# A change to a kernel

A Trainium2 kernel in Tile. Each change is traced through the code before it is run; then its result is given, and at the end why.

## The inputs

From the reference program:

~~~python
D_MODEL = 1024
BATCH = 1
SEQ = 512
DEPTH = 2
HEAD_DIM = 64
GROUP_HEADS = 4
GROUP_WIDTH = GROUP_HEADS * HEAD_DIM
N_GROUPS = 4
MIX_WIDTH = N_GROUPS * GROUP_WIDTH
BLOCK = 128
NEG_INF = -1e30
FOX_H = GROUP_HEADS
FOX_BIAS_INIT = 3.0
MLA_H = GROUP_HEADS
MLA_Q_RANK = D_MODEL // 4
MLA_KV_RANK = D_MODEL // 8
MLA_NOPE = HEAD_DIM
MLA_ROPE = HEAD_DIM // 2
MLA_V = HEAD_DIM
ROPE_THETA = 10000.0
SB_H = GROUP_HEADS
SWA_H = GROUP_HEADS
SWA_KV_H = 2
WINDOW = 128
D_FF = ((8 * D_MODEL + 767) // 768) * 256
ALPHA = (2.0 * DEPTH) ** 0.25
BETA = (8.0 * DEPTH) ** -0.25
SPLIT_SIZES = (
    FOX_H * HEAD_DIM, FOX_H * HEAD_DIM, FOX_H * HEAD_DIM, FOX_H,
    MLA_Q_RANK, MLA_KV_RANK, MLA_ROPE,
    SB_H * HEAD_DIM, SB_H * HEAD_DIM, SB_H * HEAD_DIM,
    SWA_H * HEAD_DIM, SWA_KV_H * HEAD_DIM, SWA_KV_H * HEAD_DIM,
)
IN_WIDTH = sum(SPLIT_SIZES)
MIX_WIDTH_2 = D_MODEL
DA_WIDTH = MIX_WIDTH_2 // 2
SC_WIDTH = MIX_WIDTH_2 // 4
DA_HEAD_DIM = 64
Q_BLOCK = 128
def setup_inputs(seed=0):
    out = dict(first_inputs(seed))
    for name, value in second_inputs(seed + 1).items():
        if name != "x":
            out[name + "_2"] = value
    return out
def setup_inputs(seed=0):
    import zlib
    import numpy as np
    out = dict(_drawn_inputs(seed))
    spreads = {}
    factors = {'fox_b_f': 26.392,
     'mla_g_q': 8.0,
     'mla_g_kv': 4.183,
     'swa_sinks': 3.68,
     'mix_g': 2.832,
     'ffn1_norm_2': 4.28,
     'lam_k1_2': 5.857,
     'lam_k2_2': 8.0,
     'subln_gain_2': 20.45,
     'lru_conv_b_2': 13.626,
     'lru_ba_2': 170.939,
     'lru_bx_2': 64.0,
     'ffn2_norm_2': 6.345,
     'final_norm_2': 21.102,
     'mix_norm_2': 3.077,
     'lru_wa_2': 3.109}
    for name, (base, spread) in spreads.items():
        noise = np.random.default_rng([zlib.crc32(name.encode()), seed]).standard_normal(out[name].shape)
        drawn = base * np.exp(spread * noise) if base else spread * noise
        out[name] = __import__('jax').numpy.asarray(drawn.astype(out[name].dtype))
    for name, factor in factors.items():
        out[name] = (out[name] * factor).astype(out[name].dtype)
    return out
~~~

## The kernel

This version passes the check below. Parts that the changes do not touch are left out, as marked.

~~~python
import math
from contextlib import ExitStack
import numpy as np
import concourse.bass as bass
import concourse.tile as tile
from concourse import mybir
from concourse._compat import with_exitstack
F32 = mybir.dt.float32
F32R = mybir.dt.float32r
BF16 = mybir.dt.bfloat16
I32 = mybir.dt.int32
AF = mybir.ActivationFunctionType
ALU = mybir.AluOpType
AX = mybir.AxisListType
P = 128
S = 512
D = 1024
ND = D // P
# ... lines 19 to 23 left out
NEG = -1e30
# ... lines 25 to 30 left out
def _constants():
# ... lines 32 to 36 left out
    anti = np.ascontiguousarray(ident[::-1])
# ... lines 38 to 40 left out
    alibi = np.where(band[:, None, :], -slopes[None, :, None] * dist[:, None, :], NEG).astype(np.float32)
# ... lines 42 to 44 left out
    cos, sin = np.cos(ang).T, np.sin(ang).T
    c32 = np.concatenate([cos, cos], 0)
    s32 = np.concatenate([-sin, sin], 0)
    sc = np.float32(96.0 ** -0.5)
    rope = np.concatenate([c32, s32, c32 * sc, s32 * sc], 0).astype(np.float32)
    sel = np.zeros((P, 4, P), np.float32)
    for h in range(4):
        sel[64 + h, h] = 1.0
        sel[96 + h, h] = 1.0
# ... lines 54 to 65 left out
    return {"c_causal": causal, "c_strict": strict, "c_ident": ident, "c_anti": anti,
            "c_alibi": alibi, "c_rope": rope, "c_sel": sel, "c_gate": gate, "c_oh": oh,
            "c_t5m": np.ascontiguousarray(t5m)}
@with_exitstack
def model_kernel(ctx: ExitStack, tc: tile.TileContext, A: dict, out: bass.AP, n1=DEPTH, n2=DEPTH):
    nc = tc.nc
    V, T, SC, G = nc.vector, nc.tensor, nc.scalar, nc.gpsimd
    gp = ctx.enter_context(tc.tile_pool(name="gp", bufs=1))
    wp = ctx.enter_context(tc.tile_pool(name="wp", bufs=1))
    tp = ctx.enter_context(tc.tile_pool(name="tp", bufs=1))
    sp = ctx.enter_context(tc.tile_pool(name="sp", bufs=3))
# ... lines 77 to 86 stand in the diff
        return pp.tile([P, 512], F32, tag="pv", bufs=1, name=name)
    def tmp(name="tmp"):
        return tp.tile([P, 512], F32, tag="tmp", bufs=6, name=name)
    pend = []
    def tick(us, run=False):
        for p in pend:
            p[0] -= us
        while run and pend and pend[0][0] <= 0:
            pend.pop(0)[1]()
    def later(us, fn, after=False):
        last = max([p[0] for p in pend], default=0.0)
        pend.append([last + us if after else max(us, last), fn])
    def flush():
        while pend:
            pend.pop(0)[1]()
    gp.tile([P, 96], F32, name="lead")
    sp.tile([P, 40], F32, name="foot", bufs=1)
    X = gp.tile([P, ND, S], F32, name="X")
    XH = gp.tile([P, ND, S], F32R, name="XH")
    XL = gp.tile([P, ND, S], F32R, name="XL")
# ... lines 107 to 111 left out
    def wchunk(w, r0, nkt, c0, ncol, split=True, parts=1, place=None):
        raw = wp.tile([P, 1056], F32, tag="raw", bufs=3, name="raw")
# ... lines 114 to 117 left out
        hv, lv = place if place is not None else wsplit(nkt, ncol)
        if place is None:
            SC.copy(hv, rv)
        for i in range(0, nkt, nkt // parts):
            ks = slice(i, i + nkt // parts)
            if place is not None:
                SC.copy(hv[:, ks], rv[:, ks])
            V.tensor_sub(lv[:, ks], rv[:, ks], hv[:, ks].bitcast(F32))
        return hv, lv
    def wsplit(nkt, ncol):
        hi = wp.tile([P, 1024], F32R, tag="whi", bufs=4, name="whi")
# ... lines 129 to 131 left out
    def mm3(ps, wh, wl, xh, xl, start, stop, us):
        T.matmul(ps, wh, xh, start=start, stop=False)
        T.matmul(ps, wh, xl, start=False, stop=False)
        T.matmul(ps, wl, xh, start=False, stop=stop)
        tick(us, True)
# ... lines 137 to 147 left out
    def rsqrt(ve, n, out=None):
# ... lines 149 to 156 left out
        for i in range(3):
            V.tensor_mul(q, y, y)
            V.tensor_mul(q, q, hv)
            V.scalar_tensor_tensor(y if i < 2 or out is None else out, q, 1.5, y, op0=ALU.add, op1=ALU.mult)
        return y if out is None else out
# ... lines 162 to 176 left out
        ps = pvt("wake")
# ... lines 178 to 227 left out
    identb = gp.tile([P, P], BF16, name="identb")
    masks = {nm: gp.tile([P, P], BF16, name=nm) for nm in ("c_causal", "c_strict")}
    def load_masks(ap_):
        raws = [ap_.tile([P, 512], F32, tag="PT", bufs=2, name="mraw")[:, :P] for _ in masks]
        for nm, raw in zip(masks, raws):
            G.dma_start(raw, A[nm])
        V.tensor_copy(identb, ident)
        for nm, raw in zip(masks, raws):
# ... lines 236 to 265 left out
    class Norm1:
# ... lines 267 to 271 left out
        def pair(self, q, ps):
            if q == 0:
                with tc.high_priority(offset=PRIO):
                    for t in range(2):
                        V.scalar_tensor_tensor(X[:, t], X[:, t], ALPHA, ps[t], op0=ALU.mult, op1=ALU.add)
                    V.tensor_add(SA, X[:, 0], X[:, 1])
                def stats():
                    st = pvt("st")
                    tok_sums(st, 0, SA, range(NB), qcol)
                    m0 = sp.tile([P, NB], F32, tag="m0", name="m0")
                    self.m0 = m0
                    def bc():
                        bp = sct()
                        for j in range(NB):
                            bcast(bp[:, j * P:(j + 1) * P], m0[:, j:j + 1])
                            tick(0.11)
                        with tc.high_priority(offset=PRIO):
                            for t in (2, 3, 0, 1, 4, 5, 6, 7):
                                if t < 2:
                                    V.tensor_sub(X[:, t], X[:, t], bp)
                                    self.square(t)
                                else:
                                    V.scalar_tensor_tensor(X[:, t], X[:, t], ALPHA, bp,
                                                           op0=ALU.mult, op1=ALU.subtract)
                                if t == 3 and self.then is not None:
                                    self.then()
                    with tc.high_priority(offset=PRIO):
                        V.tensor_copy(m0, st[:, :NB])
                    later(1.0, bc)
                later(2.0, stats)
                return
            for m in range(2):
                t = 2 * q + m
                V.tensor_add(X[:, t], X[:, t], ps[m])
                G.tensor_add(SA, SA, X[:, t])
                self.square(t)
        def bank(self, hh, t0, bank):
# ... lines 309 to 317 left out
        def half(self, hh, banks):
# ... lines 319 to 324 left out
            def stats():
# ... lines 326 to 328 left out
                with tc.high_priority(offset=PRIO):
                    nm = sp.tile([P, 2], F32, tag="nmean", name="nmean")
# ... lines 331 to 373 left out
            if hh and self.nxt is not None:
                later(0.0, self.rest)
    def out_pairs(w, nkt, hview, consume, qs):
        for q in qs:
            pq = [mmt("o"), mmt("o")]
            for k0 in range(0, nkt, 4):
                n = min(4, nkt - k0)
                wh, wl = wchunk(w, k0 * P, n, q * 256, 256)
                for m in range(2):
                    c = slice(m * P, (m + 1) * P)
# ... lines 384 to 387 left out
    def out_halves(w, nkt, hview, consume, qs, bank=None, ahead=False):
        want = [(q, k0) for q in qs for k0 in range(0, nkt, 4)]
        got = {}
        if ahead:
            got = {(q, k0): wchunk(w, k0 * P, 4, q * 256, 256) for q, k0 in want}
            return lambda: halves(nkt, hview, consume, qs, bank, w, want, got)
        halves(nkt, hview, consume, qs, bank, w, want, got)
    def halves(nkt, hview, consume, qs, bank, w, want, got):
        for hh in range(2):
            hs = slice(hh * HALF, (hh + 1) * HALF)
            banks = {q: mmt("oh") for q in qs}
# ... lines 399 to 401 left out
            seen = {q: 0 for q in qs}
            for q, k0 in order:
# ... lines 404 to 407 left out
                for m in range(2):
                    c = slice(m * P, (m + 1) * P)
                    for k in range(n):
                        hi, lo = hview(k0 + k)
                        first = seen[q] == 0
                        seen[q] += 1
                        mm3(banks[q][:, m * HALF:(m + 1) * HALF], wh[:, k, c], wl[:, k, c], hi[:, hs], lo[:, hs],
                            first, seen[q] == 2 * nkt, MH)
                if bank is not None and seen[q] == 2 * nkt:
                    bank(hh, 2 * q, banks[q])
            flush()
            consume(hh, [(2 * q, banks[q]) for q in qs])
    def half_units(units, between=None):
        res = []
        for hh in range(2):
            if hh:
                flush()
                if between is not None:
                    between()
            hs = slice(hh * HALF, (hh + 1) * HALF)
            banks = [mmt("hg"), mmt("hg")]
            for k in range(ND):
                for u in range(2):
                    wh, wl = units[u][k // 4]
                    for m in range(2):
                        c = slice(m * P, (m + 1) * P)
                        mm3(banks[u][:, m * HALF:(m + 1) * HALF], wh[:, k % 4, c], wl[:, k % 4, c],
                            XH[:, k, hs], XL[:, k, hs], k == 0 and m == 0, k == ND - 1 and m == 1, MH)
            res.append(banks)
        return res
    def half_group(w0, c0, w1, c1):
        ch = []
        for k0 in (0, 4):
            ch.append((wchunk(w0, k0 * P, 4, c0, 256, parts=PARTS), wchunk(w1, k0 * P, 4, c1, 256, parts=PARTS)))
        return half_units(list(zip(*ch)))
    def g_unit(w, c0, evac, ncol=256, bank=mmt, ch=None, parts=1):
        if ch is None:
            ch = [wchunk(w, k0 * P, 4, c0, ncol, parts=parts) for k0 in (0, 4)]
        yield from g_chunks(ch, evac, ncol, bank)
# ... lines 447 to 462 stand in the diff
                T.matmul(ps, XH[:, k, js], wh[:, k % 4], start=(k == 0), stop=False)
# ... lines 464 to 471 stand in the diff
    class Fill:
        def __init__(self, gens):
            self.gens, self.done, self.last, self.credit = list(gens), 0, 1000, 0.0
        def pull(self, last=1000):
            while self.gens and self.done < last:
                try:
                    return next(self.gens[0])
                except StopIteration:
                    self.gens.pop(0)
                    self.done += 1
            return None
        def fill(self, us):
            self.credit += us
            while self.credit > 0:
                c = self.pull(self.last)
                if c is None:
                    self.credit = 0
                    return
                self.credit -= c
# ... lines 491 to 496 stand in the diff
            HL = [fp.tile([P, 2, S], F32R, name=f"hl{p}") for p in range(NPAIR)]
            def evac(g, u, hi, lo, bcv, shape):
                def v(ap):
                    return ap.rearrange("p (m s) -> p m s", m=2) if shape == 2 else ap
                if bcv is not None:
                    gs, us = tmp("gs"), tmp("us")
                    V.tensor_mul(v(gs), v(g), bcv)
                    V.tensor_mul(v(us), v(u), bcv)
                    SC.activation(gs, gs, AF.Silu)
                    V.tensor_mul(us, gs, us)
                    h = us
                else:
                    gs, h = tmp("gs"), tmp("h")
                    SC.activation(gs, g, AF.Silu)
                    V.tensor_mul(h, gs, u)
                SC.copy(hi, v(h))
                V.tensor_sub(lo, v(h), hi.bitcast(F32))
            gnext = []
            for p in range(NPAIR):
                if p == 4 and mid is not None:
                    mid()
                if p == 0 and first_half:
                    if res is None:
                        res = half_group(gate, 0, up, 0)
                    if box is not None:
                        rms_later(box, 1.0)
                        drain(g_unit(gate, 256, lambda m, ps: gnext.append(ps), bank=sct))
                        flush()
                    for hh in range(2):
                        hs = slice(hh * HALF, (hh + 1) * HALF)
                        bcv = None
                        if box is not None:
                            bcv = BC[:, hs].unsqueeze(1).to_broadcast([P, 2, HALF])
                        evac(res[hh][0], res[hh][1], HH[p][:, :, hs], HL[p][:, :, hs], bcv, 2)
                    continue
                gps, gnext = gnext, []
                if not gps:
                    drain(g_unit(gate, p * 256, lambda m, ps: gps.append(ps), ch=ch[0] if p == 1 else None))
                if p == 0:
                    flush()
                def up_evac(m, ps):
                    evac(gps[m], ps, HH[p][:, m], HL[p][:, m], BC if box is not None else None, 1)
# ... lines 539 to 541 left out
            tail(down, 2 * NPAIR, hview)
# ... lines 543 to 549 left out
    class Step:
        def tr(self, ap_):
            n = len(self.kb)
            pt = ptt()
            for a in range(n):
                T.transpose(pt[:, a * P:(a + 1) * P], self.pr[:, a * P:(a + 1) * P], ident)
                tick(0.11)
            self.pts = ap_.tile([P, 512], F32, tag="PT", bufs=2, name="PT")
            pt_evac(self.pts[:, :n * P], pt[:, :n * P])
        def pvs(self):
            for a, j in enumerate(self.kb):
                T.matmul(self.pv_out(), self.pts[:, a * P:(a + 1) * P], self.vfn(j),
                         start=(a == 0), stop=(a == len(self.kb) - 1))
                tick(0.215)
            if self.fin is not None:
                self.fin()
    def run_steps(steps, ap_, fill, quota, lag=2):
        n = len(steps)
        live = []
# ... lines 569 to 578 left out
    def layer1(l):
        w_in = A["w_in"][l]
        with tc.tile_pool(name="at1", bufs=1) as ap_:
            O = [ap_.tile([P, NB, 256], F32, tag=f"O{g}", name=f"O{g}") for g in range(4)]
            rope = ap_.tile([P, S], F32, name="rope")
            sel = ap_.tile([P, 4, P], F32R, name="sel")
            bf = ap_.tile([P, 32], F32, name="bf")[:, 0:1]
            alibi = ap_.tile([P, 4, 256], BF16, name="alibi")
# ... lines 587 to 623 left out
            for k0 in range(0, ND, 2):
# ... lines 625 to 634 left out
                ks = slice(k0 % 4, k0 % 4 + 2)
# ... lines 636 to 695 left out
            CR = ap_.tile([P, S], F32R, name="CR")
# ... lines 697 to 713 left out
            fox = {}
            def fq_evac(m, ps):
                if m == 0:
                    fox["qk"] = ap_.tile([P, 4, S], F32, tag="qk", name="foxqk")
                SC.activation(fox["qk"][:, m], ps, AF.Copy, scale=0.125)
            def fk_evac(m, ps):
                V.tensor_copy(fox["qk"][:, 2 + m], ps)
# ... lines 721 to 726 left out
            late = {}
            def sq_evac(m, ps):
                if m == 0:
                    late["sqk"] = ap_.tile([P, 4, S], F32, tag="m1", name="sqk")
                SC.activation(late["sqk"][:, m], ps, AF.Copy, scale=0.125)
            def sk_evac(m, ps):
                V.tensor_copy(late["sqk"][:, 2 + m], ps)
            def sv_evac(j, ps):
                if j == 0:
                    late["sv"] = ap_.tile([P, NB, 256], F32, tag="m2", name="sv")
                SC.copy(late["sv"][:, j], ps)
            mla = {}
            def g_mla_w():
# ... lines 740 to 756 left out
                for j in range(NB):
                    js = slice(j * P, (j + 1) * P)
                    ps = mmt("mv")[:, :256].rearrange("p (h d) -> p h d", h=4)
                    T.matmul(ps, LH[:, 2, js], kvh[:, :, 64:128], start=True, stop=False)
                    T.matmul(ps, LH[:, 2, js], kvl[:, :, 64:128], start=False, stop=False)
                    T.matmul(ps, LL[:, 2, js], kvh[:, :, 64:128], start=False, stop=True)
                    tick(MH, True)
# ... lines 764 to 784 left out
            wd = {}
            def wq_evac(m, ps):
                if m == 0:
                    wd["qk"] = ap_.tile([P, 4, S], F32, tag="qk", name="wqk")
                SC.activation(wd["qk"][:, m], ps, AF.Copy, scale=0.125)
            def wkv_evac(m, ps):
                if m == 0:
                    for kv in range(2):
                        SC.copy(wd["qk"][0:64, 2 + kv], ps[64 * kv:64 * kv + 64])
                        V.tensor_copy(wd["qk"][64:128, 2 + kv], ps[64 * kv:64 * kv + 64])
                else:
                    vt = tmp("vt")
                    SC.copy(vt, ps)
                    def fn():
                        vp = ptt()
                        for j in range(NB):
                            T.transpose(vp[:, j * P:(j + 1) * P], vt[:, j * P:(j + 1) * P], ident)
                            tick(0.11)
                        wd["v"] = ap_.tile([P, 544], F32, tag="wv", name="wv")
                        V.tensor_copy(wd["v"][:, :S], vp)
                    later(1.0, fn)
            def norm_group(g):
                ss = sp.tile([P, NB], F32, tag="ss", name="ss")
                for i in range(NB):
                    jk = tmp("jk")
                    SC.activation(jk[:, :256], O[g][:, i], AF.Square, accum_out=ss[:, i:i + 1])
# ... lines 811 to 813 left out
                for i in range(NB):
                    V.tensor_scalar(O[g][:, i], O[g][:, i], r[:, i:i + 1], None, op0=ALU.mult)
            def turn_group(g, c):
                ps = (mmt if g else sct)("tg")
                for i in range(NB):
                    T.transpose(ps[:, i * P:(i + 1) * P], O[g][:, i, c * P:(c + 1) * P], ident)
                    tick(0.11)
                split_scaled(XH[:, 2 * g + c], XL[:, 2 * g + c], ps, col("mix_g", 8 * l + 2 * g + c))
            wo = {}
            w_o = A["w_o"][l]
            def xview(k):
                return XH[:, k], XL[:, k]
            def g_wo(q, ks, start, stop):
                for k in ks:
                    if (q, k // 4) not in wo:
                        wo[q, k // 4] = wchunk(w_o, (k // 4) * 512, 4, q * 256, 256)
                    wh, wl = wo[q, k // 4]
                    for m in range(2):
                        if start and k == ks[0]:
                            wo["ps", 2 * q + m] = mmt("o")
                        c = slice(m * P, (m + 1) * P)
# ... lines 835 to 847 stand in the diff
                return pr["pv"][:, b * 256 + i * 64:b * 256 + (i + 1) * 64]
            def pv_all(pr, b):
                return pr["pv"][:, b * 256:(b + 1) * 256].rearrange("p (i d) -> p i d", i=NB)
            def soft_step(h, i, scores, kb, vfn, extra, hd, pr, b, Og, use_sink):
                def make():
                    st = Step()
                    if i == 0:
                        hd["rs"] = sp.tile([P, NB], F32, tag="rs", name="rs")
                        hd["nm"] = sp.tile([P, NB], F32, tag="nm", name="nm")
# ... lines 857 to 863 stand in the diff
                    st.pr = ap_.tile([P, 512], F32, tag="PR", bufs=4, name="PR")
                    SC.activation(st.pr[:, :nk], s[:, :nk], AF.Exp, bias=nm[:, i:i + 1], accum_out=rs[:, i:i + 1])
                    st.kb, st.vfn, st.fin = kb, vfn, None
                    st.pv_out = lambda: pv_place(pr, b, i)
                    if i == NB - 1:
                        def fin():
                            if use_sink:
                                V.tensor_scalar(nm, nm, sink[:, h:h + 1], None, op0=ALU.add)
                                SC.activation(nm, nm, AF.Exp)
                                V.tensor_add(rs, rs, nm)
                            ri = sp.tile([P, NB], F32, tag="ri", name="ri")
                            V.reciprocal(ri, rs)
                            V.tensor_tensor(Og[:, :, h * 64:(h + 1) * 64], pv_all(pr, b),
                                            ri.unsqueeze(2).to_broadcast([P, NB, 64]), ALU.mult)
                        st.fin = fin
                    return st
                return make
            sticks = [0]
            def stick_step(h, i, pr, b):
# ... lines 883 to 892 stand in the diff
                        om, cp = [ap_.tile([P, 3 * S], F32, tag=tg, name=nm_)[:, :544]
                                  for tg, nm_ in (("LH", "om2"), ("LL", "cp2"))]
                    else:
                        om, cp = [ap_.tile([P, 544], F32, tag=tg, bufs=1, name=tg) for tg in ("om", "cp")]
                    SC.activation(be[:, :nk], s[:, :nk], AF.Sigmoid)
                    SC.activation(om[:, :nk], s[:, :nk], AF.Sigmoid, scale=-1.0)
                    V.memset(cp[:, nk:nk + 1], 1.0)
                    V.tensor_tensor_scan(cp[:, 0:nk][:, ::-1], om[:, :nk][:, ::-1], om[:, :nk][:, ::-1], 1.0,
                                         ALU.mult, ALU.bypass)
                    V.tensor_mul(be[:, :nk], be[:, :nk], cp[:, 1:nk + 1])
                    st.pr, st.kb, st.fin = be, list(range(i + 1)), None
                    st.vfn = lambda j: late["sv"][:, j, h * 64:(h + 1) * 64]
                    st.pv_out = lambda: pv_place(pr, b, i)
                    if i == NB - 1:
# ... lines 907 to 914 stand in the diff
                hd, pr = {}, {}
                for i in range(NB):
                    nk = (i + 1) * P
                    def scores(h=h, i=i, nk=nk):
                        s = sct()
                        T.matmul(s[:, :nk], mla[h][0][:, i * P:(i + 1) * P], mla[h][1][:, :nk], start=True, stop=False)
                        tick(nk * 4 / 2400)
                        return s
                    steps.append(((0, 1, 3, 4)[h], soft_step(
                        h, i, scores, list(range(i + 1)), lambda j, h=h: mla["v"][:, j, h * 64:(h + 1) * 64],
                        lambda s, i=i: cmask(s, i, "c_causal"), hd, pr, 0, O[1], False)))
            for u in range(2):
                hds, pr = [{}, {}], {}
                for i in range(NB):
# ... lines 929 to 944 stand in the diff
                    for b in range(2):
                        steps.append((7, stick_step(2 * u + b, i, pr, b)))
            for u in range(2):
                hds, pr = [{}, {}], {}
# ... lines 949 to 969 stand in the diff
            wkv = g_unit(w_in, 2212, wkv_evac, parts=PARTS)
            for _ in range(8):
                next(wkv)
            flush()
            drain(gw)
            drain(g_mla_qk(0))
            for _ in range(4):
                next(wkv)
            fill = Fill([g_mla_qk(1), wkv, g_mla_qk(2), g_mla_qk(3),
# ... lines 979 to 981 left out
            limits = {0: 2, 4: 3, 8: 4, 12: 7, 32: 10, 48: 1000}
            quotas = {0: 1.5, 32: 1.75, 48: 0.9, 52: 0.35, 57: 0.5}
            at = {}
            def on(s, *fns):
                at.setdefault(s, []).extend(fns)
# ... lines 987 to 993 stand in the diff
            on(54, lambda: turn_group(3, 0), more(1, (2, 3), True))
            on(55, lambda: turn_group(3, 1), more(0, (6, 7), False), more(1, (6, 7), False))
            on(57, lambda: turn_group(2, 0))
            on(58, lambda: turn_group(2, 1), more(0, (4, 5), False), more(1, (4, 5), False))
            quo = [0]
            def quota(s):
                fill.last = limits.get(s, fill.last)
# ... lines 1001 to 1005 left out
            def ffn_chunk(i, u):
# ... lines 1007 to 1013 left out
                pre[u].append(wchunk((A["w_gate"], A["w_up"])[u][l], 512 * i, 4, 0, 256, parts=4,
                                     place=[x.rearrange("p (k c) -> p k c", c=256) for x in t]))
            for j, iu in enumerate(((0, 0), (0, 1), (1, 0), (1, 1))):
                on(59 + 2 * j, lambda iu=iu: ffn_chunk(*iu))
            run_steps(steps, ap_, fill, quota, LAG)
            norm_group(0)
            later(TG, lambda: turn_group(0, 0))
            later(0.0, lambda: turn_group(0, 1))
            fill.need(1000)
            flush()
            ln = Norm1(lambda t: col("ln1_g", 8 * l + t), lambda t: col("ln1_b", 8 * l + t))
            ln.pace = True
            drain(g_wo(0, (0, 1), False, True))
            ln.pair(0, [wo["ps", 0], wo["ps", 1]])
            drain(g_wo(1, (0, 1), False, True))
            ln.then = lambda: ln.pair(1, [wo["ps", 2], wo["ps", 3]])
            last = out_halves(w_o, ND, xview, ln.half, (2, 3), ln.bank, ahead=True)
            ch1 = []
            def second_pair():
                for w in (A["w_gate"][l], A["w_up"][l]):
                    ch1.append([wchunk(w, k0 * P, 4, 256, 256) for k0 in (0, 4)])
            with tc.manual_schedule(engines={mybir.EngineType.DVE, mybir.EngineType.Activation}):
                last()
                res = half_units(pre, second_pair)
        nxt = None
# ... lines 1039 to 1041 left out
        def tail2(down, nkt, hview):
            out_pairs(down, nkt, hview, ln2.pair, (0, 1))
            out_halves(down, nkt, hview, ln2.half, (2, 3), ln2.bank)
# ... lines 1045 to 1049 left out
    def setup2():
        LQ = tmp("LQ").rearrange("p (a c) -> p a c", a=4)
        for i, nm in enumerate(("lam_q1_2", "lam_k1_2", "lam_q2_2", "lam_k2_2")):
            G.dma_start(LQ[:, i], A[nm].rearrange("l d -> (l d)").partition_broadcast(P))
# ... lines 1054 to 1089 left out
        def fn():
            ps = pvt()
            T.matmul(ps[:8, :384], rb, oh[:32, :384], start=True, stop=True)
# ... lines 1093 to 1095 left out
    def layer2(l):
        w_in = A["w_in_2"][l]
        box = {}
        def res_pair(nxt, scale):
            def f(q, ps):
                for m in range(2):
                    t = 2 * q + m
                    V.scalar_tensor_tensor(X[:, t], ps[m], scale, X[:, t], op0=ALU.mult, op1=ALU.add)
                    if nxt is not None:
# ... lines 1105 to 1112 left out
        def final_tail(down, nkt, hview):
# ... lines 1114 to 1121 left out
            def consume(hh, banks):
                hs = slice(hh * HALF, (hh + 1) * HALF)
                js = (2 * hh, 2 * hh + 1)
                bank = banks[0][1].rearrange("p (m s) -> p m s", m=2)
# ... lines 1126 to 1157 left out
        with tc.tile_pool(name="at2", bufs=1) as ap_:
            YH = ap_.tile([P, ND, S], F32R, name="YH")
            YL = ap_.tile([P, ND, S], F32R, name="YL")
            anti = ap_.tile([P, P], F32R, name="anti")
# ... lines 1162 to 1168 left out
            drain(g_unit(w_in, 0, lambda m, ps: keep.append(ps)))
# ... lines 1170 to 1209 left out
            for m in range(2):
                for which, bn in enumerate(("lru_ba_2", "lru_bx_2")):
                    ps = mmt("bd")
                    T.matmul(ps, bds[m, which], xr[m], start=True, stop=True)
                    tick(0.86, True)
# ... lines 1215 to 1218 left out
            for m in range(2):
                a = ap_.tile([P, S], F32, tag="PR0", bufs=3, name="a")
                SC.activation(a, g2[m, 0], AF.Exp, scale=nsp[:, 2 * l + m:2 * l + m + 1])
                lru.append(a)
            ps_ = []
            for m in range(2):
# ... lines 1225 to 1235 left out
                ps_.append(p)
            for m in range(2):
                SC.activation(ps_[m], ps_[m], AF.Sqrt)
            for m in range(2):
                p, ig = ps_[m], g2[m, 1]
# ... lines 1241 to 1270 left out
            T5 = {}
            def bias(h):
# ... lines 1273 to 1275 left out
                G.dma_start(traw, src)
                T5[h] = [ap_.tile([P, 2, 256], F32R, tag=tg, bufs=2, name=tg) for tg in ("TH", "TL")]
                SC.copy(T5[h][0], traw)
                G.tensor_sub(T5[h][1], traw, T5[h][0].bitcast(F32))
            bias(0)
            def da_step(h, i, a, hd):
# ... lines 1282 to 1307 stand in the diff
                        SC.activation(pa[:, :nk], s[:, :nk], AF.Exp, bias=nm[:, a, i:i + 1],
                                      accum_out=rs[:, a, i:i + 1])
                    if a == 0:
                        hd["p0"] = pa
                        return None
                    p0 = hd["p0"]
                    c = sp.tile([P, 1], F32, tag="cc", name="cc")
                    with tc.high_priority(offset=AFTER):
                        V.reciprocal(c, rs[:, 1, i:i + 1])
                        V.scalar_tensor_tensor(c, c, lamc[:, l:l + 1], rs[:, 0, i:i + 1], op0=ALU.mult, op1=ALU.mult)
                        V.scalar_tensor_tensor(p0[:, :nk], pa[:, :nk], c, p0[:, :nk], op0=ALU.mult, op1=ALU.subtract)
                    st.pr, st.kb, st.fin = p0, list(range(i + 1)), None
                    st.vfn = lambda j: v[:, j, h * P:(h + 1) * P]
                    def pv_out():
                        if "pv" not in hd:
                            hd["pv"] = pvt()
                        return hd["pv"][:, i * P:(i + 1) * P]
                    st.pv_out = pv_out
                    if i == NB - 1:
                        def fin():
# ... lines 1328 to 1330 left out
                            V.scalar_tensor_tensor(o, hd["pv"].rearrange("p (i d) -> p i d", i=NB), -1.0,
# ... lines 1332 to 1341 left out
                            def fn():
                                ps = ptt()
                                for i_ in range(NB):
                                    T.transpose(ps[:, i_ * P:(i_ + 1) * P], o[:, i_], ident)
                                    tick(0.11)
                                split_scaled(YH[:, h], YL[:, h], ps, col("subln_gain_2", l))
                            later(10.0, fn)
                        st.fin = fin
                    return st
                return make
            fill = Fill([g_unit(w_in, 1792, sc_c_evac), g_unit(w_in, 2048, sc_x_evac),
# ... lines 1353 to 1361 stand in the diff
                        for m in range(2):
                            if first and kk == ks[0]:
                                wo["ps", 2 * q_ + m] = mmt("o")
                            c = slice(m * P, (m + 1) * P)
                            mm3(wo["ps", 2 * q_ + m], wh[:, kk % 4, c], wl[:, kk % 4, c], YH[:, kk], YL[:, kk],
                                first and kk == ks[0], last and kk == ks[-1], MF)
                            yield MF
            live = []
# ... lines 1370 to 1375 stand in the diff
                if s < len(seq):
                    h, i, a = seq[s]
                    st = da_step(h, i, a, hds[h])()
                    if st is not None:
# ... lines 1380 to 1386 stand in the diff
                    tail.fill(0.75)
                if s >= 7 and s % 2 == 1 and (s - 7) // 2 < 16:
                    live[(s - 7) // 2].pvs()
            while tail.pull() is not None:
                pass
            drain(g_wo([0, 1, 2], False, False))
            flush()
            p2 = [sct("o"), sct("o")]
            def pair2(k0, first):
                wh, wl = wchunk(w_o, k0 * P, 4, 512, 256)
                for kk in range(4):
                    for m in range(2):
                        c = slice(m * P, (m + 1) * P)
                        mm3(p2[m], wh[:, kk, c], wl[:, kk, c], YH[:, k0 + kk], YL[:, k0 + kk],
                            first and kk == 0, not first and kk == 3, MF)
            pair2(4, True)
            drain(g_wo([3], False, True))
            rp = res_pair(lambda t: col("ffn2_norm_2", 8 * l + t), 1.0)
            for q_ in range(2):
                rp(q_, [wo["ps", 2 * q_], wo["ps", 2 * q_ + 1]])
            pair2(0, False)
            rp(2, p2)
            out_pairs(w_o, ND, lambda kk: (YH[:, kk], YL[:, kk]), rp, (3,))
            rms_later(box)
        tail = final_tail if l == n2 - 1 else ffn_tail(lambda t: col("ffn1_norm_2", 8 * (l + 1) + t))
        ffn(A["ffn2_gate_2"][l], A["ffn2_up_2"][l], A["ffn2_down_2"][l], box, False, tail)
    if not n1:
        load_columns()
        with tc.tile_pool(name="xin", bufs=1) as xp_:
# ... lines 1416 to 1423 left out
    if n2 and not n1:
        setup2()
        for t in range(ND):
# ... lines 1427 to 1432 left out
    if not n2:
        for j in range(NB):
            for hh in range(2):
                ps = mmt("fin")
                for t in range(4):
                    T.transpose(ps[:, t * P:(t + 1) * P], X[:, 4 * hh + t, j * P:(j + 1) * P], ident)
# ... lines 1439 to 1448 left out
def kernel(**inputs):
# ... lines 1450 to 1457 left out
    for name, a in arrays.items():
        aps[name] = nc.dram_tensor(name, a.shape, mybir.dt.from_np(a.dtype), kind="ExternalInput").ap()
    out = nc.dram_tensor("out", (1, S, D), F32, kind="ExternalOutput").ap()
# ... lines 1461 to 1464 left out
~~~

## The check

Each version is built for the chip and then run in the instruction-level simulator with its race detector on. The run must end, and the outputs must be finite and agree with the reference within bounds. A version can fail by a data race, a semaphore race, a deadlock, NaN or inf, wrong values, a read of memory that it has not written, or a refusal by the build. The simulator fills memory that was never written with NaN and refuses most reads of bytes that still belong to an earlier tile. Tile gives a tile its slot at its first write; tiles of one tag take their slots in the order in which the code first writes them, while other ready work may be reordered; a deadlock over slots is found when the kernel is built.

## Change 1, to the kernel above

~~~diff
--- before.py
+++ after.py
@@ -77,10 +77,24 @@
     pp = ctx.enter_context(tc.tile_pool(name="pp", bufs=1, space=bass.MemoryType.PSUM))
     dp = ctx.enter_context(tc.tile_pool(name="dp", bufs=1, space=bass.MemoryType.DRAM))
     ctx.enter_context(tc.manual_schedule(engines={mybir.EngineType.PE}))
+    banks = {"mm": [0, 1, 2, 3], "sc": [4, 5]}
+    holding = [0]
+    def in_turn(kind, name):
+        i = banks[kind].pop(0)
+        banks[kind].append(i)
+        return pp.tile([P, 512], F32, tag=f"bank{i}", bufs=1, name=name)
     def mmt(name="mm"):
-        return pp.tile([P, 512], F32, tag="mm", bufs=4, name=name)
+        return in_turn("mm", name)
     def sct(name="sc"):
-        return pp.tile([P, 512], F32, tag="sc", bufs=2, name=name)
+        return in_turn("sc", name)
+    def more_scores():
+        assert holding[0] == 0 and len(banks["mm"]) == 4
+        banks["sc"] += banks["mm"][2:]
+        del banks["mm"][2:]
+    def more_sums(first):
+        n = slice(0, 2) if first else slice(2, 4)
+        banks["mm"] = banks["sc"][n] + banks["mm"]
+        del banks["sc"][n]
     def ptt():
         return pp.tile([P, 512], F32, tag="pt", bufs=1, name="pt")
     def pvt(name="pv"):
@@ -447,16 +461,20 @@
     def g_chunks(ch, evac, ncol=256, bank=mmt):
         for m in range(ncol // P):
             ps = bank("u")
+            holding[0] += 1
             c = slice(m * P, (m + 1) * P)
             for k in range(ND):
                 wh, wl = ch[k // 4]
                 mm3(ps, wh[:, k % 4, c], wl[:, k % 4, c], XH[:, k], XL[:, k], k == 0, k == ND - 1, MF)
+                if k == ND - 1:
+                    holding[0] -= 1
+                    evac(m, ps)
                 yield MF
-            evac(m, ps)
     def g_unit_tok(w, c0, evac):
         ch = [wchunk(w, k0 * P, 4, c0, 256) for k0 in (0, 4)]
         for j in range(NB):
             ps = mmt("ut")[:, :256]
+            holding[0] += 1
             js = slice(j * P, (j + 1) * P)
             for k in range(ND):
                 wh, wl = ch[k // 4]
@@ -464,8 +482,10 @@
                 T.matmul(ps, XH[:, k, js], wl[:, k % 4], start=False, stop=False)
                 T.matmul(ps, XL[:, k, js], wh[:, k % 4], start=False, stop=(k == ND - 1))
                 tick(MH, True)
+                if k == ND - 1:
+                    holding[0] -= 1
+                    evac(j, ps)
                 yield MH
-            evac(j, ps)
     def drain(g):
         for _ in g:
             pass
@@ -491,6 +511,9 @@
         def need(self, n):
             while self.done < n and self.pull() is not None:
                 pass
+        def settle(self):
+            while holding[0]:
+                self.credit -= self.pull()
     def ffn(gate, up, down, box, first_half, tail, mid=None, res=None, ch=(None, None)):
         with tc.tile_pool(name="ffn", bufs=1) as fp:
             HH = [fp.tile([P, 2, S], F32R, name=f"hh{p}") for p in range(NPAIR)]
@@ -835,13 +858,23 @@
                         mm3(wo["ps", 2 * q + m], wh[:, k % 4, c], wl[:, k % 4, c], XH[:, k], XL[:, k],
                             start and k == ks[0], stop and k == ks[-1], MF)
                         yield MF
-            def pair_scores(nk, pr, b, ops):
-                if b == 0:
-                    pr["s"] = [sct(), sct()]
-                    for b_ in range(2):
-                        T.matmul(pr["s"][b_][:, :nk], *ops(b_), start=True, stop=False)
-                    tick(nk * 8 / 2400)
-                return pr["s"][b]
+            def pair_scores(pr, b, i, groups, widths, ops, extra):
+                if b == 0 and i == groups[0][0]:
+                    for g in groups:
+                        bank, off = [sct(), sct()], 0
+                        for j in g:
+                            for b_ in range(2):
+                                pr["s", j, b_] = bank[b_][:, off:off + widths[j]]
+                                T.matmul(pr["s", j, b_], *ops(b_, j), start=(j == g[0]), stop=False)
+                            tick(widths[j] * 4 / 2400 + 0.2)
+                            off += widths[j]
+                    for g in groups:
+                        for j in g:
+                            for b_ in range(2):
+                                extra(pr["s", j, b_], b_, j, j == g[-1])
+                return pr["s", i, b]
+            def together(i):
+                return [(0, 1)] if i < 2 else [(2,), (3,)]
             def pv_place(pr, b, i):
                 if "pv" not in pr:
                     pr["pv"] = pvt()
@@ -857,7 +890,8 @@
                     rs, nm = hd["rs"], hd["nm"]
                     nk = len(kb) * P
                     s = scores()
-                    extra(s)
+                    if extra is not None:
+                        extra(s)
                     V.tensor_reduce(nm[:, i:i + 1], s[:, :nk], axis=AX.X, op=ALU.max, negate=True)
                     if use_sink:
                         V.tensor_tensor(nm[:, i:i + 1], nm[:, i:i + 1], nsink[:, h:h + 1], ALU.min)
@@ -883,10 +917,10 @@
                 def make():
                     st = Step()
                     nk = (i + 1) * P
-                    s = pair_scores(nk, pr, b, lambda c: (
-                        late["sqk"][64 * c:64 * c + 64, h // 2, i * P:(i + 1) * P],
-                        late["sqk"][64 * c:64 * c + 64, 2 + h // 2, :nk]))
-                    cmask(s, i, "c_strict")
+                    s = pair_scores(pr, b, i, together(i), [P, 2 * P, 3 * P, 4 * P], lambda c, j: (
+                        late["sqk"][64 * c:64 * c + 64, h // 2, j * P:(j + 1) * P],
+                        late["sqk"][64 * c:64 * c + 64, 2 + h // 2, :(j + 1) * P]),
+                        lambda s, c, j, last: cmask(s, j, "c_strict", last))
                     be = ap_.tile([P, 512], F32, tag="PR", bufs=4, name="be")
                     odd, sticks[0] = sticks[0] % 2, sticks[0] + 1
                     if odd:
@@ -907,8 +941,8 @@
                         st.fin = lambda: SC.copy(O[2][:, :, h * 64:(h + 1) * 64], pv_all(pr, b))
                     return st
                 return make
-            def cmask(s, i, nm):
-                T.matmul(s[:, i * P:(i + 1) * P], identb, masks[nm], start=False, stop=True)
+            def cmask(s, i, nm, last=True):
+                T.matmul(s[:, i * P:(i + 1) * P], identb, masks[nm], start=False, stop=last)
                 tick(0.11)
             steps = []
             for h in range(4):
@@ -929,16 +963,16 @@
                     for b in range(2):
                         h = 2 * u + b
                         kb = [i] if i == 0 else [i - 1, i]
-                        def scores(i=i, b=b, u=u, kb=kb, pr=pr):
-                            return pair_scores(len(kb) * P, pr, b, lambda c: (
-                                wd["qk"][64 * c:64 * c + 64, u, i * P:(i + 1) * P],
-                                wd["qk"][64 * c:64 * c + 64, 2 + u, kb[0] * P:(kb[-1] + 1) * P]))
-                        def extra(s, h=h, kb=kb):
-                            T.matmul(s[:, :len(kb) * P], identb, alibi[:, h, 256 - len(kb) * P:], start=False, stop=True)
+                        def extra(s, c, j, last, u=u):
+                            T.matmul(s, identb, alibi[:, 2 * u + c, 256 - min(j + 1, 2) * P:], start=False, stop=last)
                             tick(0.11)
+                        def scores(i=i, b=b, u=u, pr=pr, extra=extra):
+                            return pair_scores(pr, b, i, [(0, 1) if i < 2 else (2, 3)], [P] + [2 * P] * 3, lambda c, j: (
+                                wd["qk"][64 * c:64 * c + 64, u, j * P:(j + 1) * P],
+                                wd["qk"][64 * c:64 * c + 64, 2 + u, max(j - 1, 0) * P:(j + 1) * P]), extra)
                         steps.append((4, soft_step(
                             h, i, scores, kb, lambda j, u=u: wd["v"][:, j * P + u * 64:j * P + (u + 1) * 64],
-                            extra, hds[b], pr, b, O[3], True)))
+                            None, hds[b], pr, b, O[3], True)))
             for u in range(2):
                 pr = {}
                 for i in range(NB):
@@ -949,21 +983,22 @@
                 for i in range(NB):
                     for b in range(2):
                         h, nk = 2 * u + b, (i + 1) * P
-                        def scores(i=i, b=b, u=u, nk=nk, pr=pr):
-                            return pair_scores(nk, pr, b, lambda c: (
-                                fox["qk"][64 * c:64 * c + 64, u, i * P:(i + 1) * P],
-                                fox["qk"][64 * c:64 * c + 64, 2 + u, :nk]))
-                        def extra(s, h=h, i=i, nk=nk):
-                            T.matmul(s[:, :nk], sel[:, h], CR[:, :nk], start=False, stop=False)
+                        def extra(s, c, j, last, u=u):
+                            nk = (j + 1) * P
+                            T.matmul(s, sel[:, 2 * u + c], CR[:, :nk], start=False, stop=False)
                             tick(max(0.11, nk / 2400))
-                            cmask(s, i, "c_causal")
+                            cmask(s, j, "c_causal", last)
+                        def scores(i=i, b=b, u=u, pr=pr, extra=extra):
+                            return pair_scores(pr, b, i, [(i,)], [P, 2 * P, 3 * P, 4 * P], lambda c, j: (
+                                fox["qk"][64 * c:64 * c + 64, u, j * P:(j + 1) * P],
+                                fox["qk"][64 * c:64 * c + 64, 2 + u, :(j + 1) * P]), extra)
                         def values(j, h=h):
                             while len(fv_done) <= j:
                                 fill.pull()
                             return fv[:, j, h * 64:(h + 1) * 64]
                         steps.append((9, soft_step(
                             h, i, scores, list(range(i + 1)), values,
-                            extra, hds[b], pr, b, O[0], False)))
+                            None, hds[b], pr, b, O[0], False)))
             gw = g_mla_w()
             next(gw)
             drain(g_unit(w_in, 1956, wq_evac, parts=PARTS))
@@ -987,7 +1022,9 @@
             def more(q, ks, start):
                 return lambda: fill.gens.append(g_wo(q, ks, start, False))
             LAG = 3
+            on(15, fill.settle, more_scores)
             on(16 + LAG + 1, lambda: norm_group(1))
+            on(47, lambda: more_sums(False))
             on(32 + LAG + 1, lambda: norm_group(3))
             on(48 + LAG + 1, lambda: fill.need(10), flush, lambda: turn_group(1, 0), lambda: norm_group(2))
             on(53, lambda: turn_group(1, 1), more(0, (2, 3), True))
@@ -1282,26 +1319,35 @@
                 def make():
                     st = Step()
                     nk = (i + 1) * P
-                    nb_ = min(nk, 256)
                     if i == 2 and a == 0 and h < 3:
                         bias(h + 1)
                     if i == 0 and a == 0:
                         hd["rs"] = sp.tile([P, 2, NB], F32, tag="rs2", name="rs2")
                         hd["nm"] = sp.tile([P, 2, NB], F32, tag="nm2", name="nm2")
                     rs, nm = hd["rs"], hd["nm"]
-                    if a == 0:
-                        hd["s"] = [sct(), sct()]
-                        for b in range(2):
-                            ps_ = slice(64 * b, 64 * b + 64)
-                            T.matmul(hd["s"][b][:, :nk], q[ps_, h, i * P:(i + 1) * P], k[ps_, h, :nk],
-                                     start=True, stop=False)
-                        tick(nk * 8 / 2400)
-                        for b in range(2):
-                            for w in range(2):
-                                T.matmul(hd["s"][b][:, nk - nb_:nk], anti, T5[h][w][:, b, 256 - nb_:],
-                                         start=False, stop=(w == 1))
-                        tick(0.44)
-                    s = hd["s"][a]
+                    if a == 0 and i in (0, 2):
+                        groups = [(0, 1)] if i == 0 else [(2,), (3,)]
+                        for g in groups:
+                            bank, off = [sct(), sct()], 0
+                            for j in g:
+                                w = (j + 1) * P
+                                for b in range(2):
+                                    ps_ = slice(64 * b, 64 * b + 64)
+                                    hd["s", j, b] = bank[b][:, off:off + w]
+                                    T.matmul(hd["s", j, b], q[ps_, h, j * P:(j + 1) * P], k[ps_, h, :w],
+                                             start=(j == g[0]), stop=False)
+                                tick(w * 4 / 2400 + 0.2)
+                                off += w
+                        for g in groups:
+                            for j in g:
+                                w = (j + 1) * P
+                                n = min(w, 256)
+                                for b in range(2):
+                                    for t in range(2):
+                                        T.matmul(hd["s", j, b][:, w - n:], anti, T5[h][t][:, b, 256 - n:],
+                                                 start=False, stop=(t == 1 and j == g[-1]))
+                                tick(0.48)
+                    s = hd["s", i, a]
                     pa = ap_.tile([P, 512], F32, tag=f"PR{a}", bufs=3 - a, name="PR")
                     with tc.high_priority(offset=AFTER):
                         V.tensor_reduce(nm[:, a, i:i + 1], s[:, :nk], axis=AX.X, op=ALU.max, negate=True)
@@ -1353,9 +1399,9 @@
                          g_unit(w_in, 1536, sc_b_evac)])
             wo = {}
             w_o = A["w_out_2"][l]
-            def g_wo(ks, first, last):
+            def g_wo(ks, first, last, qs=(0, 1)):
                 for kk in ks:
-                    for q_ in range(2):
+                    for q_ in qs:
                         if (q_, kk // 4) not in wo:
                             wo[q_, kk // 4] = wchunk(w_o, (kk // 4) * 512, 4, q_ * 256, 256)
                         wh, wl = wo[q_, kk // 4]
@@ -1370,6 +1416,7 @@
             seq = [(h, i, a) for h in range(4) for i in range(NB) for a in range(2)]
             hds = [{} for _ in range(4)]
             tail = Fill([])
+            more_scores()
             for s in range(len(seq) + 8):
                 if s >= 6 and s % 2 == 0 and s // 2 - 3 < 16:
                     live[s // 2 - 3].tr(ap_)
@@ -1380,7 +1427,10 @@
                         live.append(st)
                 if s == 26:
                     fill.need(3)
-                    tail.gens.append(g_wo([6, 7, 4, 5], True, False))
+                    tail.gens.append(g_wo([6, 7, 4, 5], True, False, (0,)))
+                if s == len(seq):
+                    more_sums(True)
+                    tail.gens.append(g_wo([6, 7, 4, 5], True, False, (1,)))
                 if fill.gens:
                     fill.fill(1.2)
                 else:
~~~

### Trace

1. The hunks in order.
- Allocator: tags `mm` (bufs=4) and `sc` (bufs=2) become `bank0`..`bank5`, each bufs=1, picked by `pop(0)`/`append`. `more_scores` and `more_sums` move two banks between the lists.
- `g_chunks`, `g_unit_tok`: `holding` counter, and evac moved before the last yield.
- `Fill.settle` is new.
- `pair_scores`, `together`: several score blocks per bank, with start on the first and stop on the last.
- `soft_step`, `stick_step`, `cmask`, swa and fox closures: use the new keys.
- `on(15 ...)`, `on(47 ...)`: 4/2 becomes 2/4, then 4/2 again.
- `da_step`: blocks 0 and 1 share a bank; blocks 2 and 3 are issued together.
- Layer 2 `g_wo` gets `qs`; `more_scores()` before the loop, `more_sums(True)` at s = 32.

2. PSUM space. Six bank tags plus `pt` and `pv` are eight 2 KiB banks. That fits exactly.

3. Grouped scores: does a second block lose the first? For swa i=0, widths are [128, 256] and offsets 0 and 128. Block 0 has start=True and clears the bank's bits; block 1 has start=False, finds its bits clear and overwrites. The extras then add, because both bit ranges are set. Group (2, 3) is 256+256 = 512 columns, one bank. Stick (0, 1) is 128+256 = 384. No start follows inside a bank, so the sums stand. The missing stop on the earlier block has no effect on the chip, as the Trainium skill's PSUM page states for `last_mm`.

4. Do two row tiles meet in one bank? Head b=0 reads partitions 0-63 and always writes `bank[0]`; b=1 reads 64-127 and writes `bank[1]`. A bank sees one row tile until the K=128 extras, which use all rows. No new collision appears.

5. Keys. For stick i=3, `together(3)` is [(2,),(3,)] and `groups[0][0]` is 2, so nothing is issued; `pr["s", 3, b]` was written at i=2, b=0. For i=1, (0, 1) was issued at i=0. Fox uses [(i,)] each time. The view is `widths[j]` wide and `s[:, :nk]` matches. `alibi[:, 2u+c, 256 - min(j+1,2)*P:]` matches widths 128 and 256. All keys exist before use.

6. Layer 2 scores against probability slots. At s=2p with i=2, blocks 2 and 3 take four banks; the last two wait for the exps of pairs p-2 and p-1. The exp of pair p-1 needs the PR0 slot (bufs=3) of pair p-4, whose transposes were issued at s=2(p-1). They are earlier on PE, so this wait ends. T5 slices: j=0 gives w=n=128, j=3 gives w=512 and n=256; both fit. `bias(h + 1)` takes the second slot of TH/TL while T5[h] is read, which bufs=2 permits.

7. `settle` at step 15. `holding` is 1 only inside a unit, and that unit is at `gens[0]`, so pulls end at k=7 and None is not reached. `more_scores` then sees 0 and four mm banks. At 47, `sc[2:4]` are the banks of stick block 3, whose matmuls were all issued at step 44. The counts go back to 4 and 2.

8. Layer 2 end. At s=26 `fill.need(3)` exhausts fill, and ps 0 and ps 1 take the two mm banks. At s=32 two score banks join the front of mm, and ps 2 and ps 3 take them. Four sums, four banks, and p2 takes the remaining two sc banks. Is YH[:, 2] written before `g_wo([0, 1, 2])` reads it? Its fn is due 10 us after the h=2 `fin` at s=29; about 3 us of transposes and PV, 7 us of tail and 5 us of kk=0 and 1 come first, so it is emitted in time.

9. Layer 1 end, the same question: which mm tiles stay live across other `mmt` calls? Formerly tag `mm` had four interchangeable slots, and a new tile took a free one. Now the bank is fixed by position in the list. `wo["ps", 0]` is allocated when the generator from `on(53 ..., more(0, (2, 3), True))` is first pulled. It stays live until `drain(g_wo(0, (0, 1), False, True))` and `ln.pair(0, ...)`, both after `run_steps`. These accumulators do not touch `holding`, and nothing takes their banks out of the rotation.

10. Run it. `fill.need(10)` at 52 leaves fill empty; lines 979 to 981 and 1001 to 1005 are left out, but `quotas` gives 0.35 from 52 and 0.5 from 57, with MF about 0.64. Name the mm list A, B, C, D.
- 52: `turn_group(1, 0)` takes A.
- 53: `turn_group(1, 1)` takes B; the first pull gives ps 0 bank C, credit about -0.3.
- 54: `turn_group(3, 0)` takes D; the next pull gives ps 1 bank A.
- 55: `turn_group(3, 1)` takes B.
- 57: `turn_group(2, 0)` asks for C.
Bank C still belongs to ps 0. The transposes into C need its release; that release needs ps 0's remaining matmuls and the `ln.pair` read. PE is under `manual_schedule`, so those matmuls stand behind the transposes.

11. Does another timing of the pulls avoid it? ps 0 to ps 3 are all started before ps 0 is finished, because both `(2, 3), True` generators precede `drain(g_wo(0, (0, 1), ...))`. With four banks in strict turn, no other `mmt` may fall between ps 0 and ps 0's release. That needs ps 0 after `turn_group(2, 1)` at 58. If ps 0 came at 55 after the turn, then ps 1, turn(2,0), turn(2,1) and ps 2 follow, and ps 2 gets ps 0's bank. Any pull between 53 and 57 closes the cycle. The earlier code had two slots free beside ps 0 and ps 1 for the turns, and those were reused as each was evacuated.

12. Weighing. Grouped accumulation, keys and layer 2 hand-over hold. The fixed rotation against the long-lived `wo["ps", ...]` sums of layer 1 makes PE wait on a bank whose release lies behind it in PE's own order. The build's slot allocation should meet this cycle before any value is computed. The remaining doubt is the unseen quota lines. The forecast is a deadlock.

Verdict before the run: it deadlocks (chance of passing: 21 in 100).

### Result

The version deadlocked.

~~~text
DeadlockException: Deadlock detected!
Tile tg_2398 (needed by I-2399, InstMatmult from kernel.py::842) is waiting for a slot of tag 'bank2' of pool 'pp' (bufs=1); all of that tag's slots are held by o_2309.
Tile whi_2760 (needed by I-2762, InstTensorCopy from kernel.py::134) is waiting for a slot of tag 'whi' (without tag= or offset=, a tile's tag is its name) of pool 'wp' (bufs=4); all of that tag's slots are held by whi_2305, whi_2463, whi_2575, whi_2670.
Tile raw_2776 (needed by I-2777, InstDMACopy from kernel.py::129) is waiting for a slot of tag 'raw' (without tag= or offset=, a tile's tag is its name) of pool 'wp' (bufs=3); all of that tag's slots are held by raw_2758, raw_2764, raw_2770.
If the tiles on a line above must be live at the same time, raise bufs= for their tag or give some of them another tag.
  line 1511, in kernel: with tile.TileContext(nc) as tc:
~~~

## Trying a fix

Steps 9 to 11 found this fault. `tg_2398`, a transpose target of `turn_group`, waits for `bank2`, held by `o_2309`, a layer 1 `wo["ps", ...]` sum unfinished behind it on PE. The `whi` and `raw` waits likely follow from that. Sums must leave the rotation while live.

~~~diff
--- before.py
+++ after.py
@@ -88,4 +88,12 @@
     def sct(name="sc"):
         return in_turn("sc", name)
+    held = []
+    def hold_sum(name):
+        ps = mmt(name)
+        held.append(banks["mm"].pop())
+        return ps
+    def return_sums():
+        banks["mm"] += held
+        del held[:]
     def more_scores():
         assert holding[0] == 0 and len(banks["mm"]) == 4
@@ -854,5 +862,5 @@
                     for m in range(2):
                         if start and k == ks[0]:
-                            wo["ps", 2 * q + m] = mmt("o")
+                            wo["ps", 2 * q + m] = hold_sum("o")
                         c = slice(m * P, (m + 1) * P)
                         mm3(wo["ps", 2 * q + m], wh[:, k % 4, c], wl[:, k % 4, c], XH[:, k], XL[:, k],
@@ -1061,4 +1069,5 @@
             ln = Norm1(lambda t: col("ln1_g", 8 * l + t), lambda t: col("ln1_b", 8 * l + t))
             ln.pace = True
+            return_sums()
             drain(g_wo(0, (0, 1), False, True))
             ln.pair(0, [wo["ps", 0], wo["ps", 1]])
~~~

The turns now alternate over banks that no sum holds. All four sums start by `fill.need(1000)`; `return_sums` then restores four banks, oldest sum first, the order in which `ln.pair` frees them for `out_halves`. Risks are an `mmt` call while the list is empty, which the old four slots would also have refused, and, if layer 2's `keep` sums also live across left-out `mmt` calls, a later hidden deadlock. Neither looks likely enough to outweigh the cure. Chance of passing: 75 in 100.

The patched version passed the check.

The pass confirms that taking the open sums out of the rotation is enough, not that it is the only cure: by step 11, no sum opened before the last turn would also avoid the cycle. The patched version was not run on a chip. The patch cures the fault for the check and keeps every part of the change; a turn can use only banks that no sum holds, as before. "`keep` sums also live across left-out `mmt` calls" guesses at left-out lines. That the `whi` and `raw` waits followed from the `bank2` wait is borne out, since the patch changes neither tag.

## Why change 1 failed

The deciding rule is that a tile waits for a slot of its own tag, even while another tag's slot is free; the message shows it by naming a single-slot tag with one holder. Before the change `tag="mm", bufs=4` let a turn take whichever slot was free, so long-lived sums and short-lived turns could share the tag as long as one slot was free or could be released.

On a chip. The build stops while the instructions are being ordered, so no program exists and nothing reaches a chip.

The trace in hindsight. Steps 9 to 11 decided it, with the real cause; the rotation in step 10 recounts correctly and lands on ps 0's bank at the seventh `mmt` of its count (A, B, C, D, A, B, C), the fourth after ps 0 itself.

Step 7 does not prove "that unit is at `gens[0]`": after eight and four `next(wkv)`, `wkv` holds a bank while `Fill` lists `g_mla_qk(1)` first. The claim holds at step 15 if `wkv` is finished by then, which rests partly on left-out lines. The patched version keeps `settle` and its assertion, and passed.

Step 10 leaned on left-out quota lines, step 8 on estimated times. The message settles that an "o" tile blocks a "tg" tile; it does not say which turn or which sum.

To carry over. When a shared tag with several slots is split into single-slot tags handed out in fixed rotation, list every tile that stays open across other allocations from that rotation, and count whether the turn returns to its bank while it is still open. It is a deadlock when the release then depends on work that stands behind the new tile's write in an engine's fixed order, as the sums' remaining matmuls did on PE.
